# A change to a kernel

A Trainium2 kernel in raw Bass. Each change is traced through the code before it is run; then its result is given, and at the end why.

## The inputs

From the reference program:

~~~python
D_MODEL = 1024
BATCH = 1
SEQ = 512
DEPTH = 2
CHUNK = 64
N_META = 16
PAD_FRONT = 128 - N_META
Q_BLOCK = 128
NORM_EPS = 1e-6
NEG_INF = -1e30
A_HEADS = 8
A_DIM = 64
IDX_HEADS = 8
IDX_DIM = 64
IDX_SCALE = (IDX_DIM ** -0.5) * (IDX_HEADS ** -0.5)
TOPK_MAX = 256
B_HEADS = 4
B_DK = 64
B_DV = 128
GLA_GATE_RANK = 16
GLA_TAU = 16.0
C_HEADS = 4
C_DK = 64
C_DV = 128
ROPE_BASE = 10000.0
D_HEADS = 8
D_DIM = 64
REL_BUCKETS = 32
REL_MAX_DIST = 128
SPLIT_AB = (A_HEADS * A_DIM, A_HEADS * A_DIM, A_HEADS * A_DIM, A_HEADS * A_DIM,
            IDX_HEADS * IDX_DIM, IDX_DIM, IDX_HEADS,
            B_HEADS * B_DK, B_HEADS * B_DK, B_HEADS * B_DV, B_HEADS * B_DV, GLA_GATE_RANK)
SPLIT_CD = (C_HEADS * C_DK, C_HEADS * C_DK, C_HEADS * C_DV, C_HEADS * C_DV,
            D_HEADS * D_DIM, D_HEADS * D_DIM, D_HEADS * D_DIM, D_HEADS * D_DIM)
W_AB = sum(SPLIT_AB)
W_CD = sum(SPLIT_CD)
MIX_AB = A_HEADS * A_DIM + B_HEADS * B_DV
N_EVEN = (DEPTH + 1) // 2
def setup_inputs(seed=0):
    out = dict(first_inputs(seed))
    for name, value in second_inputs(seed + 1).items():
        if name != "x":
            out[name + "_2"] = value
    return out
def setup_inputs(seed=0):
    import zlib
    import numpy as np
    out = dict(_drawn_inputs(seed))
    spreads = {}
    factors = {'rel_bias': 6.849,
     'a_q_a_norm_2': 8.0,
     'a_kv_a_norm_2': 6.006,
     'a_q_head_norm_2': 8.0,
     'a_k_head_norm_2': 8.0,
     'ffn2_norm_2': 8.0,
     'a_pool_scale_2': 7.666}
    for name, (base, spread) in spreads.items():
        noise = np.random.default_rng([zlib.crc32(name.encode()), seed]).standard_normal(out[name].shape)
        drawn = base * np.exp(spread * noise) if base else spread * noise
        out[name] = __import__('jax').numpy.asarray(drawn.astype(out[name].dtype))
    for name, factor in factors.items():
        out[name] = (out[name] * factor).astype(out[name].dtype)
    return out
~~~

## The kernel

This version passes the check below. Parts that the changes do not touch are left out, as marked.

~~~python
import numpy as np
import concourse.bass as bass
from concourse import mybir
from contextlib import ExitStack
F32 = mybir.dt.float32
F32R = mybir.dt.float32r
BF16 = mybir.dt.bfloat16
ALU = mybir.AluOpType
ACT = mybir.ActivationFunctionType
AX = mybir.AxisListType
P = 128
D = 1024
KT = D // P
SEQ = 512
META = 16
# ... lines 16 to 18 left out
NT = SEQ // P
# ... lines 20 to 30 left out
LH = 4
# ... lines 32 to 38 left out
QT, QN = KT // 2, SEQ // 2
# ... lines 40 to 45 left out
def shape_constants():
# ... lines 47 to 63 left out
    lg = np.log(1.0 - 2.0 ** (-5.0 - np.arange(LH)))
# ... lines 65 to 93 left out
def bucket_constants():
    rel = np.arange(BIAS_SPAN) - (T - 1)
    n = -rel
    ret = np.where(n < 0, 16, 0)
# ... lines 98 to 100 left out
    b = ret + np.where(n < 8, n, np.minimum(large, 15))
# ... lines 102 to 114 left out
        self.weight, self.rows, self.cols, self.evac, self.form, self.bank = weight, rows, cols, evac, form, bank
        self.kts = rows[1] // P
def weight_plan():
    blocks, first = [], {}
    def add(name, weight, layer, row0, nrows, col0, ncols, evac, form="F", bank=None):
        first[name] = len(blocks)
        for c in range(col0, col0 + ncols, BC):
            w = min(BC, col0 + ncols - c)
            n = (NT + (form == "T1")) if form[0] == "T" else -(-w // P) * (1 + (form == "H"))
            j = n * ((c - col0) // BC)
            blocks.append(Block((weight, layer), (row0, nrows), [(c, w, 0)], evac * n, form, bank[j:j + n] if bank else None))
    add("iq", "w_in_ab", 0, 0, D, 2048, 512, "A", "F", [0, 1, 2, 3])
    first["narrow"] = len(blocks)
    blocks.append(Block(("w_in_ab", 0), (0, D), [(2560, 64, 0), (2560, 64, 64), (4168, 16, 128), (4168, 16, 144), (2624, 8, 160)], "DD", "W", [0, 2]))
    add("bq", "w_in_ab", 0, 0, D, 2632, 256, "D", "W", [0, 2])
    add("bk", "w_in_ab", 0, 0, D, 2888, 256, "D", "W", [0, 2])
    add("bv", "w_in_ab", 0, 0, D, 3144, 512, "A", "T1", [0, 1, 2, 3, 0, 1, 2, 3, 0, 1])
    add("bg", "w_in_ab", 0, 0, D, 3656, 512, "D", "W", [2, 0, 2, 0])
# ... lines 133 to 139 stand in the diff
    add("ck", "w_in_cd", 0, 0, D, 256, 256, "D", "W", [2, 0])
    add("cv", "w_in_cd", 0, 0, D, 512, 512, "A", "T1", [2, 3, 0, 1, 2, 3, 0, 1, 2, 3])
    add("cg", "w_in_cd", 0, 0, D, 1024, 512, "D", "F", [0, 1, 2, 3])
    add("dk", "w_in_cd", 0, 0, D, 2048, 512, "D", "W", [0, 2, 4, 6])
    add("dq0", "w_in_cd", 0, 0, D, 1536, 256, "D", "F", [6, 7])
    add("dv0", "w_in_cd", 0, 0, D, 2560, 256, "A", "T1", [6, 7, 6, 7, 6])
# ... lines 146 to 151 left out
    first["second"] = len(blocks)
    def ffn(n, which, layer):
        first[f"ffn{n}"] = len(blocks)
# ... lines 155 to 166 left out
    first["mla_in"] = len(blocks)
# ... lines 168 to 184 left out
    for b in blocks:
        b.unit0 = unit
        for i, e in enumerate(b.evac):
# ... lines 188 to 192 left out
            taken = (bank, bank + 1) if b.form == "W" else (0, 1, 2) if b.form == "S" else (bank,)
# ... lines 194 to 201 left out
def evacs_before(b, engine):
    return sum(x[0] == engine for x in UNITS[:units_before(b)])
def bank_of(u):
    return UNITS[u][2]
LOW_BEFORE, HIGH_BEFORE, SEVENS = [0], [0], []
# ... lines 207 to 213 left out
def program(nc, inp, const_in, buckets_in, out, bias_line):
    ctx = ExitStack()
    sems = {}
    def S(name):
        if name not in sems:
            sems[name] = ctx.enter_context(nc.semaphore(name))
        return sems[name]
    ps = ctx.enter_context(nc.psum_tensor("ps", [P, 8, 512], F32))
# ... lines 222 to 228 left out
    XA, XB = 16512, 20736
# ... lines 230 to 238 left out
    ident = const("ident")
    xt = at("xt", S0, [P, NT, D])
# ... lines 241 to 248 left out
    agT = at("agT", 34096, [P, 4, T])
# ... lines 250 to 279 left out
    weighed = at("weighed", XA, [P, 512])
    factors = at("factors", XA + 512, [P, 512])
    bm = at("bm", 17536, [P, 2, T])
    mx = at("mx", 37552, [P, 2 + 2 * HEADS, 1])
    lg = at("lg", 41840, [P, 2, T])
    pt_first = at("pt_first", 42896, [P, 2, 5 * P])
    pt = at("pt", XB, [P, 4, 5 * P])
# ... lines 287 to 316 left out
    soft_square = at("soft_square", 51584, [P, 512])
# ... lines 318 to 325 left out
    GH = at("GH", GA + 40, [P, KT, SEQ], F32R)
    GL = at("GL", GB - 88, [P, KT, SEQ], F32R)
    both = at("both", 29744, [P, SEQ])
# ... lines 329 to 395 left out
    def load_block(sp, b):
        blk = BLOCKS[b]
        if b >= 2:
            sp.wait_ge(S("weights_low"), LOW_BEFORE[b - 1])
# ... lines 400 to 413 left out
    def seven_left(b, name, tile, extra):
# ... lines 415 to 417 left out
        return tile[:, b % 2, 0:QT, P:2 * P] if name == "S1" else extra[:, int(name[1]) - 2, :, :]
    def seven_both(name, k):
        if name[0] == "B":
            row, col = int(name[1]) - 1, int(name[2]) - 1
            c0 = (QT * row + k) * SEQ + QN * col
# ... lines 423 to 436 left out
    def seven_high(act, b):
# ... lines 438 to 440 left out
        for name in LEFT:
# ... lines 442 to 447 left out
            nc.scalar.activation(seven_left(b, name, wh, swh), seven_full(b, name), ACT.Copy).then_inc(S("weights_high"), 1)
    def seven_low(pool, b):
        for j, name in enumerate(LEFT):
            pool.wait_ge(S("weights_high"), HIGH_BEFORE[b] + j + 1)
            nc.gpsimd.tensor_tensor(seven_left(b, name, wl, swl), seven_full(b, name), seven_left(b, name, wh, swh).bitcast(F32),
                                    ALU.subtract).then_inc(S("weights_low"), 1)
# ... lines 454 to 460 stand in the diff
                pe.wait_ge(S("gate_copy"), 3 * n + ("S2", "S4", "S3").index(left) + 1)
            elif left == "A22":
                pe.wait_ge(S("gate_mid"), n + 1)
            if first and right[0] == "T":
                pe.wait_ge(S("formed_low"), 4 * f + T_ORDER.index(right) + 1)
            o = ps[:, ACCUMULATOR[j], :]
# ... lines 467 to 472 stand in the diff
                last.then_inc(S("unit_done"), 1)
            else:
                last.then_inc(S("gate_product"), 1)
    def seven_copy(act, b):
        n = SEVENS.index(b)
        for x, bank in enumerate((0, 1, 0)):
            act.wait_ge(S("gate_product"), 5 * n + x + 1)
            nc.scalar.activation(xs[x][:, :], ps[:, bank, :], ACT.Copy).then_inc(S("gate_copy"), 1)
    def seven_dve(dve, b, r):
        n, u = SEVENS.index(b), BLOCKS[b].unit0
        a, z = slice(0, QN), slice(QN, SEQ)
        add = lambda o, x, y: nc.vector.tensor_tensor(o, x, y, ALU.add)
# ... lines 485 to 499 left out
        nc.vector.tensor_tensor(sg[:, 0, z], ps[:, 1, a], r[:, z], ALU.mult).then_inc(S("evac_dve"), 1)
# ... lines 501 to 504 left out
        nc.vector.tensor_tensor(sg[:, 1, z], ps[:, 1, z], r[:, z], ALU.mult).then_inc(S("evac_dve"), 1)
# ... lines 506 to 509 left out
    def formed_sums_dve(dve, f, names):
# ... lines 511 to 513 left out
        for name in names:
            p0, p1, after = sums[name]
            dve.wait_ge(S("formed_base"), KT * f + (QT if name == "T1" else KT))
# ... lines 517 to 529 left out
    def split_high(act, b):
# ... lines 531 to 539 left out
        nc.scalar.activation(wh[:, b % 2, 0:k, 0:w], raw[:, b % 2, 0:k, 0:w], ACT.Copy).then_inc(S("weights_high"), 1)
    def split_first_high(act, h):
        ks = slice(4 * h, 4 * h + 4)
        act.wait_ge(S("raw_ready_0" if h else "raw_first"), 16)
        nc.scalar.activation(wh[:, 0, ks, :], raw[:, 0, ks, :], ACT.Copy).then_inc(S("weights_high" if h else "first_high"), 1)
    def split_low(pool, b):
# ... lines 546 to 549 left out
        if b:
            pool.wait_ge(S("weights_high"), HIGH_BEFORE[b + 1])
        k, w = BLOCKS[b].kts, blk_cols(b)
        for k0 in range(0, k, 2):
            if b == 0 and k0 % 4 == 0:
                pool.wait_ge(S("weights_high" if k0 else "first_high"), 1)
            ks = slice(k0, min(k, k0 + 2))
            nc.gpsimd.tensor_tensor(wl[:, b % 2, ks, 0:w], raw[:, b % 2, ks, 0:w], wh[:, b % 2, ks, 0:w].bitcast(F32), ALU.subtract).then_inc(S("weights_low"), 1)
    def wait_slot(pe, u):
        for v in UNITS[u][3]:
            e, n = UNITS[v][0:2]
            pe.wait_ge(S("evac_act" if e == "A" else "evac_dve"), n)
# ... lines 562 to 564 left out
        bank = bank_of(blk.unit0 + i)
# ... lines 566 to 583 left out
    def gemm_halves(pe, b, hi, lo, ready):
        blk = BLOCKS[b]
        pe.wait_ge(S("weights_low"), LOW_BEFORE[b + 1])
# ... lines 587 to 601 left out
    def unit_steps(pe, units, hi, lo):
        for b, i in units:
            wait_slot(pe, BLOCKS[b].unit0 + i)
            for k in range(BLOCKS[b].kts):
                if i == 0 and k % 2 == 0:
                    pe.wait_ge(S("weights_low"), low_count(b, k))
                gemm_k(pe, b, i, k, hi, lo)
                yield
    SUMS_AT = {"cd": (1, 3), "ffn0": (1, KT - 1)}
    def gemm(pe, b, hi, lo, ready=None, sums=None):
        blk = BLOCKS[b]
        for i in range(len(blk.evac)):
            wait_slot(pe, blk.unit0 + i)
            for k in range(blk.kts):
                if i == 0 and k % 2 == 0:
                    pe.wait_ge(S("weights_low"), low_count(b, k))
                if i == 0 and ready:
                    ready(k)
                gemm_k(pe, b, i, k, hi, lo)
                if sums and (i, k) == SUMS_AT.get(sums, (0, KT - 1)):
                    late_sum_pe(pe, sums)
# ... lines 623 to 632 left out
    def late_high(act, name, m):
# ... lines 634 to 638 left out
        else:
            act.wait_ge(S("evac_dve"), H_READY[name] + m + 1)
# ... lines 641 to 684 left out
    def late_sum_pe(pe, name):
# ... lines 686 to 697 left out
        last.then_inc(S("norm_summed"), 1)
    def late_root_act(act, name):
        i = tiles_before[name][0]
        act.wait_ge(S("norm_summed"), i + 1)
# ... lines 702 to 733 left out
    def lat_act(act, m):
        n = tiles_before["qlat"][1] + m
        act.wait_ge(S("evac_dve"), UNITS[BLOCKS[FIRST["mla_in"]].unit0 + LAT_UNIT[m]][1])
# ... lines 737 to 740 left out
    def lat_dve(dve, m):
# ... lines 742 to 746 left out
        acc = lat_squares[:, m // 3, :]
        if m in (0, 3):
            nc.vector.tensor_copy(acc, tmp[:, m % 2, 0:SEQ]).then_inc(S("square_added"), 1)
# ... lines 750 to 761 stand in the diff
        for which, n in ((0, 3 * P), (1, 2 * P)):
            nc.scalar.activation(rl[:, which * NT:(which + 1) * NT], ps[:, 4, which * NT:(which + 1) * NT], ACT.Sqrt, scale=-1.0 / n,
                                 bias=EPS).then_inc(S("norm_root"), 1)
    def lat_scale_dve(dve):
# ... lines 766 to 770 left out
    def chain_of(*gens):
        for g in gens:
            yield from g
# ... lines 774 to 780 left out
    def tri_const(kind):
        return (lambda p_: const("chunk_tri")) if kind == "gla" else (lambda p_: const("decay", 256 * p_, 256))
# ... lines 783 to 811 left out
    class Soft:
        def __init__(self, tag, tiles, q, k, v, width, scale, bias, off, lg, pt, weighed, factors, mx, gate, tile0, meta, banks, fill=None, between=None,
                     gate_ready=None, spare=None, one_bank=False, negated=False, pairs=False):
# ... lines 815 to 833 left out
        def parts(self, i):
            return 1 if self.one_bank or self.width(self.steps[i][0]) <= 512 else 2
# ... lines 836 to 848 left out
    def soft_pe(pe, A, ready):
        tg = A.tag
        ready(pe)
        N = len(A.steps)
        def scores(i):
            t, h = A.steps[i]
# ... lines 855 to 865 left out
                                            start=True, stop=True)
                    if x == parts - 1:
                        last.then_inc(S(tg + "_scores"), 1)
        def turn(i):
# ... lines 870 to 875 stand in the diff
                pe.wait_ge(S(tg + "_weighed"), i // HEADS)
            if A.meta and i >= 1:
                pe.wait_ge(S(tg + "_meta_out"), i)
            if A.meta:
                last = nc.tensor.transpose(ps[0:META, A.meta_at, 0:n], A.lg[0:n, i % 2, 0:META], ident[0:n, 0:n])
            k0 = META if A.meta else 0
            for j in range(t):
                last = nc.tensor.transpose(ps[:, A.turn_at[i % len(A.turn_at)], j * P:j * P + n], A.lg[0:n, i % 2, k0 + j * P:k0 + (j + 1) * P], ident[0:n, 0:n])
            last.then_inc(S(tg + "_probs_turned"), 1)
        def values(i):
            t, h = A.steps[i]
            c0, n = token_tile(t)
            ti, p_ = i // HEADS, h // 2
            if i + 1 >= A.skip:
                pe.wait_ge(S(tg + "_turned_out"), i + 2 - A.skip)
            if A.meta:
# ... lines 892 to 894 left out
            kts = ([0] if A.meta else []) + list(range(1, t + 1))
            for x, kt in enumerate(kts):
# ... lines 897 to 902 left out
        def spread(ti):
# ... lines 904 to 906 left out
            if A.meta:
# ... lines 908 to 929 left out
    def soft_dve(dve, A, ready):
# ... lines 931 to 933 left out
        def logits(i):
# ... lines 935 to 942 left out
            if A.negated:
                nc.vector.tensor_tensor_reduce(out=A.lg[0:n, i % 2, 0:w], in0=A.flat(i)[0:n, 0:w], in1=b, scale=A.scale(t, n, h), scalar=BIG,
                                               op0=ALU.add, op1=ALU.min, accum_out=A.mx[0:n, i % 2, :]).then_inc(S(tg + "_logits"), 1)
# ... lines 946 to 952 left out
            nc.vector.tensor_reduce(A.mx[0:n, i % 2, :], A.lg[0:n, i % 2, 0:w], AX.X, ALU.max, negate=True).then_inc(S(tg + "_max"), 1)
# ... lines 954 to 960 left out
        def invert(ti):
# ... lines 962 to 965 left out
            nc.vector.tensor_copy(A.factors[0:n, :].rearrange("p (h e) -> p h e", h=HEADS), r.broadcast_to([n, HEADS, HD])).then_inc(S(tg + "_recip"), 1)
# ... lines 967 to 1009 left out
    def soft_act(act, A, ready):
# ... lines 1011 to 1013 left out
        def exps(i):
# ... lines 1015 to 1022 left out
            nc.scalar.activation(A.lg[0:n, i % 2, 0:w], A.lg[0:n, i % 2, 0:w], ACT.Exp, bias=A.mx[0:n, i % 2, :], scale=-1.0 if A.negated else 1.0,
                                 accum_out=A.mx[0:n, x, :]).then_inc(S(tg + "_exp"), 1)
# ... lines 1025 to 1047 left out
    def ffn_act(act, f):
# ... lines 1049 to 1051 left out
        for b0, t0, pairs in ffn_blocks(f):
            if BLOCKS[b0].form == "S":
                seven_copy(act, b0)
            for p_ in range(pairs):
# ... lines 1056 to 1058 left out
                for i in range(2):
                    act.wait_ge(S("evac_dve"), UNITS[u + i][1])
# ... lines 1061 to 1076 left out
    def ffn_dve(dve, f):
# ... lines 1078 to 1080 left out
        for b0, t0, pairs in ffn_blocks(f):
            for p_ in range(pairs):
# ... lines 1083 to 1089 left out
                else:
                    for i in range(2):
# ... lines 1092 to 1094 left out
                        nc.vector.tensor_tensor(sg[:, i, :], ps[:, bank_of(u + i), :], r, ALU.mult).then_inc(S("evac_dve"), 1)
# ... lines 1096 to 1099 left out
                for i in range(2):
                    dve.wait_ge(S("unit_done"), u + i + 3)
                    up = ps[:, bank_of(u + 2 + i), :]
                    nc.vector.tensor_tensor(up, up, r, ALU.mult).then_inc(S("evac_dve"), 1)
                    dve.wait_ge(S("evac_dve"), UNITS[u + 2 + i][1])
# ... lines 1105 to 1109 left out
            for m in range(KT):
# ... lines 1111 to 1117 left out
                nc.vector.scalar_tensor_tensor(out=H[:, m, META:T], in0=ps[:, bank_of(u), :], scalar=0.5, in1=H[:, m, META:T],
                                               op0=ALU.mult, op1=ALU.add).then_inc(S("evac_dve"), 1)
# ... lines 1120 to 1127 left out
    def ffn_pe(pe, f):
        n2, l2, g2, gl2 = (lambda m: NH2[:, m, :]), (lambda m: NL2[:, m, :]), (lambda m: GH[:, m, :]), (lambda m: GL[:, m, :])
        for b0, t0, pairs in ffn_blocks(f):
            first = t0 == 0
# ... lines 1132 to 1140 left out
            for q in range(D // BC):
                gemm(pe, b0 + 2 * pairs + q, g2, gl2, (lambda k: pe.wait_ge(S("hidden_low"), low0 + k + 1)) if q == 0 else None)
    M_IN, Q_UP, KV_UP, P_OUT, M_OUT, F1 = (FIRST[n] for n in ("mla_in", "q_up", "kv_up", "out_pool", "mla_out", "ffn1"))
# ... lines 1144 to 1149 left out
    def out_pool_dve(dve, u):
        b, x = out_pool[u]
        dve.wait_ge(S("unit_done"), BLOCKS[b].unit0 + x + 1)
        nc.vector.tensor_tensor(H[:, u, META:T], ps[:, bank_of(BLOCKS[b].unit0 + x), :], H[:, u, META:T], ALU.add).then_inc(S("evac_dve"), 1)
# ... lines 1154 to 1166 left out
    def second_sp(sp):
# ... lines 1168 to 1172 left out
        for b in range(FIRST["second"] + 2, len(BLOCKS)):
            load_block(sp, b)
            if b == M_IN:
                sp.wait_ge(S("evac_dve"), evacs_before(M_IN, "D") - KT)
# ... lines 1177 to 1184 left out
    def second_act(act):
# ... lines 1186 to 1211 left out
        def q_square(j):
            act.wait_ge(S("evac_act"), evacs_before(P_OUT, "A"))
# ... lines 1214 to 1228 left out
        act.wait_ge(S("evac_act"), evacs_before(Q_UP, "A"))
# ... lines 1230 to 1259 left out
        for q in range(4):
            for j in range(3):
                b = C_IN + 3 * q + j
                if j == 2:
                    for i in range(2):
                        act.wait_ge(S("evac_dve"), UNITS[BLOCKS[b].unit0 + i][1])
# ... lines 1266 to 1319 left out
    def pool_dve(dve, g):
        dve.wait_ge(S("evac_dve"), evacs_before(Q_UP, "D") - 3 + g)
# ... lines 1322 to 1341 left out
    def second_dve(dve):
# ... lines 1343 to 1345 left out
        def in_evict(x):
# ... lines 1347 to 1350 left out
            nc.vector.tensor_tensor(dst, ps[0:n, bank_of(u), :], rstd[0:n, 0:SEQ], ALU.mult).then_inc(S("evac_dve"), 1)
# ... lines 1352 to 1385 left out
        for q in range(4):
            for i in range(2):
# ... lines 1388 to 1391 left out
                nc.vector.tensor_tensor(gcb[:, i, :], ps[:, bank_of(u - 2), :], rsq[:, :], ALU.mult).then_inc(S("evac_dve"), 1)
            for i in range(2):
# ... lines 1394 to 1397 left out
                dve.wait_ge(S("evac_dve"), UNITS[u - 2][1])
                nc.vector.tensor_tensor(cu[:, i, 2:SEQ + 2], gcb[:, i, :], ps[:, bank_of(u), :], ALU.mult).then_inc(S("evac_dve"), 1)
                dve.wait_ge(S("evac_dve"), UNITS[u][1])
# ... lines 1401 to 1406 left out
            for i in range(2):
# ... lines 1408 to 1412 left out
                nc.vector.tensor_tensor(tmp[:, i, 0:SEQ], cy[:, i, :], ps[:, bank_of(u), :], ALU.mult).then_inc(S("evac_dve"), 1)
# ... lines 1414 to 1419 left out
            dve.wait_ge(S("out_turned"), g + 1)
            nc.vector.tensor_copy(xo[:, t, k0 * P:(k0 + 4) * P], ps[:, 4 + g % 4, :]).then_inc(S("out_copied"), 1)
    def second_pe(pe):
        ffn_pe(pe, 0)
# ... lines 1424 to 1435 stand in the diff
        for g in range(4):
            gemm(pe, KV_UP + g, kh_, kl_)
        pe.wait_ge(S("side_in"), 160)
        pe.wait_ge(S("pooled"), 4)
# ... lines 1440 to 1443 left out
        for g in range(3):
            gemm(pe, Q_UP + g, qh, ql)
        def heads_pe(n):
# ... lines 1447 to 1452 left out
            for g in range(2):
                for h in range(4):
                    last = nc.tensor.transpose(ps[0:MQK, 4 + 2 * (n % 2) + g, h * P:(h + 1) * P], x[:, 4 * g + h, :], ident)
                last.then_inc(S("head_turned"), 1)
        pool_steps = unit_steps(pe, out_pool, g2, gl2)
        def pool_unit():
            for _ in range(4):
                next(pool_steps)
# ... lines 1461 to 1463 left out
        pe.wait_ge(S("evac_act"), evacs_before(P_OUT, "A"))
# ... lines 1465 to 1479 left out
        pe.wait_ge(S("evac_dve"), evacs_before(M_OUT, "D"))
# ... lines 1481 to 1487 left out
        for b in range(CV_OUT, CV_OUT + 4):
            gemm(pe, b, g2, gl2, (lambda k: pe.wait_ge(S("conv_low"), k + 1)) if b == CV_OUT else None)
        ffn_pe(pe, 3)
        for g in range(2 * NT):
# ... lines 1492 to 1494 left out
            for k in range(4):
                if g < 2:
                    pe.wait_ge(S("evac_dve"), UNITS[len(UNITS) - KT + k0 + k][1])
                last = nc.tensor.transpose(ps[:, 4 + g % 4, k * P:(k + 1) * P], H[:, k0 + k, META + t * P:META + (t + 1) * P], ident)
            last.then_inc(S("out_turned"), 1)
    OG = FIRST["out_gla"]
    og = [(OG + q, i) for q in range(4) for i in range(2)]
    def steps_in(units):
        return sum(BLOCKS[b].kts for b, i in units)
    AV, AG = FIRST["av"], FIRST["ag"]
    av_units = [(AV + q, i) for q in range(2) for i in range(NT + 1)]
    ag = [(AG + q, i) for q in range(2) for i in range(2)]
# ... lines 1507 to 1517 left out
    def dsa_evict_dve(dve, n):
        b, x = dsa_units[n]
        u = BLOCKS[b].unit0 + x
        if b < OG:
            ab_dve(dve, b, x)
        else:
            j = 2 * (b - OG) + x
            dve.wait_ge(S("unit_done"), u + 1)
            nc.vector.tensor_tensor(halves(H[:, j, :], T), banks(bank_of(u), T), halves(H[:, j, :], T), ALU.add).then_inc(S("evac_dve"), 1)
    def dsa_evict_act(act, n):
        b, x = dsa_units[n]
        if x == 1 and b < OG:
            ab_act(act, b, 0)
            ab_act(act, b, 1)
            if b == OG - 1:
# ... lines 1533 to 1536 left out
    def dsa_between(eng, i):
        if eng is dve_e[0] and i <= LATE_ROUNDS:
            next(dsa.rounds, None)
        for n, end in enumerate(DSA_ENDS):
            if eng is act_e[0]:
                if end == i - 1:
                    dsa_evict_act(eng, n)
                if end == i - 2 and dsa_units[n] == (OG - 1, 1):
                    split_high(eng, OG + 1)
            elif end == i - 1:
                dsa_evict_dve(eng, n)
        if eng is dve_e[0] and i == 7:
            eng.wait_ge(S("unit_done"), BLOCKS[ag[-1][0]].unit0 + ag[-1][1] + 1)
            step(eng, nc.vector.memset(pt[:, :, 4 * P:5 * P], 0.0))
    dsa = Soft("dsa", [0, 1, 2, 3, 4],
# ... lines 1552 to 1558 stand in the diff
            pe_e[0].wait_ge(S("evac_dve"), evacs_before(FIRST["out_dsa"], "D"))
    def units_of(name):
        b = FIRST[name]
        n = {"aq": 2, "ak": 2, "av": 2, "ag": 2, "bv": 2, "bg": 2, "iq": 2}.get(name, 1)
        return [(b + q, i) for q in range(n) for i in range(len(BLOCKS[b].evac))]
    PAIRS = HEADS // 2
    def strip_of(h, at_, n, w):
        a = strip[0:n, h, T - 1 - at_:T - at_]
        return bass.AP(a.tensor, a.offset, [list(a.ap[0]), [-1, w]])
# ... lines 1568 to 1572 left out
        if t == 0:
            return strip_of(h, 400, n, w)
        dve.wait_ge(S("bias_masked"), i - HEADS + 1)
        return bm_of(i)[0:n, 0:w]
# ... lines 1577 to 1582 stand in the diff
        pe.wait_ge(S("evac_act"), evacs_before(FIRST["bv"], "A"))
        pe.wait_ge(S("evac_dve"), 1)
        for n in range(NT * PAIRS):
            j, p_ = n // PAIRS, n % PAIRS
# ... lines 1587 to 1595 left out
            next(steps)
            next(steps)
            if n == 0:
                pe.wait_ge(S("evac_dve"), 2)
                for j in range(NT):
                    last = nc.tensor.matmul(ps[:, 2, j * 8:(j + 1) * 8], baw[32:40, META + j * P:META + (j + 1) * P], ident[32:40, 32:40],
# ... lines 1602 to 1701 left out
    def ab_act(act, b, i):
# ... lines 1703 to 1716 left out
        elif name in ("ag", "bg"):
            g = {"ag": agT, "bg": bgT}[name][:, m, :]
            act.wait_ge(S("evac_dve"), UNITS[u][1])
# ... lines 1720 to 1722 left out
    def ab_dve(dve, b, i):
# ... lines 1724 to 1729 left out
        if name == "aq":
            c = slice(m % 2 * halfT, (m % 2 + 1) * halfT)
            nc.vector.scalar_tensor_tensor(out=aqT[:, m // 2, c], in0=ps[:, bank_of(u), 0:halfT], scalar=HD ** -0.5, in1=rstd[:, c],
                                           op0=ALU.mult, op1=ALU.mult).then_inc(S("evac_dve"), 1)
            return
        if name == "ak":
            c = slice(m % 2 * halfT, (m % 2 + 1) * halfT)
            nc.vector.tensor_tensor(akT[:, m // 2, c], ps[:, bank_of(u), 0:halfT], rstd[:, c], ALU.mult).then_inc(S("evac_dve"), 1)
# ... lines 1738 to 1740 left out
        nc.vector.scalar_tensor_tensor(out=halves(dst, T), in0=banks(bank_of(u), T, n), scalar=HD ** -0.5 if name == "bq" else 1.0,
                                       in1=halves(rstd[0:n, :], T), op0=ALU.mult, op1=ALU.mult).then_inc(S("evac_dve"), 1)
    def cd_name(b):
        return [n for n in ("cq", "ck", "cv", "cg", "dk", "dq0", "dv0", "dg0", "dq1", "dv1", "dg1", "out_ret") if FIRST[n] <= b][-1]
    def cd_act(act, b, i):
        name = cd_name(b)
        u = BLOCKS[b].unit0 + i
        if name in ("cv", "dv0", "dv1"):
# ... lines 1749 to 1751 left out
            dst, c0 = {"cv": (cv, BC * (b - FIRST["cv"])), "dv0": (dv, 0), "dv1": (dv, BC)}[name]
            nc.scalar.activation(dst[0:n, i, c0:c0 + BC], ps[0:n, bank_of(u), 0:BC], ACT.Copy, scale=rtok[0:n, i:i + 1]).then_inc(S("evac_act"), 1)
        elif name in ("cg", "dg0", "dg1"):
            g = cgT[:, 2 * (b - FIRST["cg"]) + i, :] if name == "cg" else dgT[:, 2 * int(name[-1]) + i, :]
            act.wait_ge(S("evac_dve"), UNITS[u][1])
# ... lines 1757 to 1759 left out
    def cd_dve(dve, b, i):
        name = cd_name(b)
        u = BLOCKS[b].unit0 + i
        if name in ("cv", "dv0", "dv1"):
            return
        dve.wait_ge(S("unit_done"), u + 1)
        if name == "out_ret":
            m = 2 * (b - FIRST["out_ret"]) + i
            nc.vector.tensor_tensor(H[:, m, META:T], ps[:, bank_of(u), :], H[:, m, META:T], ALU.add).then_inc(S("evac_dve"), 1)
        elif name in ("ck", "dk"):
            dst = {"ck": ckT, "dk": dkT}[name][:, 2 * (b - FIRST[name]) + i, :]
            nc.vector.scalar_tensor_tensor(out=halves(dst, T), in0=banks(bank_of(u), T), scalar=HD ** -0.5 if name == "ck" else 1.0,
                                           in1=halves(rstd[:, :], T), op0=ALU.mult, op1=ALU.mult).then_inc(S("evac_dve"), 1)
        else:
            dst, m = {"cq": (cqT, 0), "cg": (cgT, 2 * (b - FIRST["cg"])), "dq0": (dqT, 0), "dq1": (dqT, 2), "dg0": (dgT, 0), "dg1": (dgT, 2)}[name]
            nc.vector.scalar_tensor_tensor(out=dst[:, m + i, :], in0=ps[:, bank_of(u), :], scalar=HD ** -0.5 if name in ("dq0", "dq1") else 1.0,
                                           in1=rstd[:, META:T], op0=ALU.mult, op1=ALU.mult).then_inc(S("evac_dve"), 1)
    C0 = FIRST["cq"]
# ... lines 1778 to 1784 stand in the diff
        return (SB_FILL[f - 1][1] if f else []) + SB_FILL[f][0]
    def rotate_pe(pe):
        pe.wait_ge(S("evac_dve"), evacs_before(FIRST["cv"], "D"))
# ... lines 1788 to 1818 left out
    class Linear:
        def __init__(self, tag, q_state, q_in, k_in, kf, kh, v, mask, decay, state, att, ob, stat, gate, tile0, prefix, center, zeta, off, junk, fill, act_unit, dve_unit, ksteps=None):
# ... lines 1821 to 1824 left out
            self.ksteps = [steps_in(x) for x in fill] if ksteps is None else ksteps
            self.first = 0 if prefix else 2
# ... lines 1827 to 1829 left out
    def chunks_of(i):
        return 1 if LSTEPS[i][0] in (0, NT) else 2
    def states_after(i):
        return sum(chunks_of(x) for x in range(i + 1))
# ... lines 1834 to 1840 stand in the diff
        for t in range(NT + 1):
            c0, n = token_tile(t)
            if t >= 4:
                for _ in range(fill):
                    next(steps)
                pe.wait_ge(S(L.tag + "_keys_out"), t - 3)
            for p_ in range(2):
                last = nc.tensor.transpose(ps[0:n, 4 + t % 4, p_ * P:(p_ + 1) * P], L.kf[:, p_, c0:c0 + n], ident)
# ... lines 1849 to 1860 left out
    def lin_turn(pe, L, t):
        n = token_tile(t)[1]
        k = t - L.tiles_off
        pe.wait_ge(S(L.tag + "_normed"), k + 1)
        if k:
            pe.wait_ge(S(L.tag + "_gated"), k)
# ... lines 1867 to 1874 stand in the diff
            c0, n = token_tile(t)
            k = i - L.first
            if k >= 0:
                if k:
# ... lines 1879 to 1889 left out
            else:
                for ci in range(chunks_of(i)):
                    last = nc.tensor.matmul(ps[:, 2 + 3 * ci, 0:256], L.kh[ci * CH:(ci + 1) * CH, t, p_ * P:(p_ + 1) * P],
                                            L.v[ci * CH:(ci + 1) * CH, t, p_ * 256:(p_ + 1) * 256], start=True, stop=True)
# ... lines 1894 to 1906 stand in the diff
                lin_turn(pe, L, t - 1)
            pe.wait_ge(S(tg + "_att_out"), k + 1)
            if k:
                pe.wait_ge(S(tg + "_out_read"), k)
# ... lines 1911 to 1936 left out
    def lin_dve(dve, L, also=None):
# ... lines 1938 to 1959 left out
        for i in range(L.first, NL_):
# ... lines 1961 to 1971 left out
            if p_ == 1 and L.center:
                dve.wait_ge(S(tg + "_out_read"), i - L.first + 1)
# ... lines 1974 to 1978 left out
    def lin_act(act, L):
        tg = L.tag
        for i in range(L.first, NL_):
# ... lines 1982 to 1987 left out
            act.wait_ge(S(tg + "_out"), i - L.first + 1)
# ... lines 1989 to 1994 left out
            if p_ == 1:
                if k >= 1:
                    lin_high(act, L, t - 1)
                act.wait_ge(S(tg + "_out_read"), i - L.first + 1)
# ... lines 1999 to 2015 left out
    def sb_pe(pe, steps):
# ... lines 2017 to 2092 left out
        for f in range(PHASES):
# ... lines 2094 to 2102 left out
            first, second = steps_in(SB_FILL[f][0]), steps_in(SB_FILL[f][1])
            sooner, between = SB_SOONER.get(f, (0, 0))
# ... lines 2105 to 2113 left out
    SB_SOONER = {0: (3, 3), 2: (0, 4), 4: (0, 3)}
# ... lines 2115 to 2156 left out
                gate_mul(dve, "ret", NT - ret.tiles_off, ps[:, 5, :], ret.gate, NT, ret.off)
# ... lines 2158 to 2173 left out
                    gate_low(dve, "ret", NT - ret.tiles_off, ret.tile0, NT, ret.off)
# ... lines 2175 to 2234 left out
    def out_tail_dve(dve, b0, wide, after):
        for m in range(KT):
# ... lines 2237 to 2242 left out
            ins.then_inc(S("evac_dve"), 1)
# ... lines 2244 to 2255 left out
    def _(sp):
# ... lines 2257 to 2260 left out
        for t in range(NT):
            sp.dma_start(xt[:, t, :], inp["x"][0, t * P:(t + 1) * P, :]).then_inc(S(f"x_in_{t}"), 16)
# ... lines 2263 to 2286 left out
    def _(pool):
        for b in range(OG + 1):
            split_low(pool, b)
        for i in range(HEADS, 5 * HEADS):
# ... lines 2291 to 2299 left out
            if i == 3 * HEADS:
                pool.wait_ge(S("unit_done"), units_before(OG))
# ... lines 2302 to 2308 left out
    def _(act):
# ... lines 2310 to 2370 left out
    def _(dve):
# ... lines 2372 to 2376 left out
        nc.vector.tensor_copy(H[:, :, 0:META], ps[:, 4, 0:KT * META].rearrange("p (k n) -> p k n", k=KT)).then_inc(S("h_done"), 1)
        for t in range(NT):
            dve.wait_ge(S("turned_in"), 2 * t + 2)
            nc.vector.tensor_copy(H[:, 0:4, META + t * P:META + (t + 1) * P], ps[:, 4 + (2 * t + 1) % 4, :].rearrange("p (k n) -> p k n", k=4)).then_inc(S("h_done"), 1)
# ... lines 2381 to 2383 left out
        nc.vector.tensor_copy(H[:, 4:8, META + t * P:META + (t + 1) * P], ps[:, 4 + (2 * t + 2) % 4, :].rearrange("p (k n) -> p k n", k=4)).then_inc(S("h_done"), 1)
# ... lines 2385 to 2397 left out
        for n, _ in enumerate(topk_steps(dve, (0, 1))):
# ... lines 2399 to 2412 left out
        for _ in range(2 * TOPK // 8 - 2 * len(gla.ksteps) - LATE_ROUNDS):
# ... lines 2414 to 2422 left out
        for b in range(C0, FIRST["dq0"]):
# ... lines 2424 to 2427 left out
            for i in range(len(BLOCKS[b].evac)):
                cd_dve(dve, b, i)
        lin_dve(dve, ret)
# ... lines 2431 to 2434 left out
    def _(pe):
        pe_e[0] = pe
        n1, l1 = (lambda m: NH1[:, m, :]), (lambda m: NL1[:, m, :])
        nx, lx = (lambda m: NH1[:, m, META:T]), (lambda m: NL1[:, m, META:T])
        pe.wait_ge(S("const_in"), 32)
        for k in range(KT):
            last = nc.tensor.transpose(ps[:, 4, k * META:(k + 1) * META], xm[:, k * P:(k + 1) * P], ident[0:META, 0:META])
        last.then_inc(S("turned_in"), 1)
        for g in range(2 * NT):
# ... lines 2444 to 2451 left out
            for k in range(4):
                last = nc.tensor.transpose(ps[:, 4 + (g + 1) % 4, k * P:(k + 1) * P], xt[:, t, (k0 + k) * P:(k0 + k + 1) * P], ident)
            last.then_inc(S("turned_in"), 1)
        pe.wait_ge(S("rows_in"), 16 * len(ROWS))
        nc.tensor.transpose(ps[:, 0, 0:NROWS], rows[:, :], ident[0:NROWS, 0:NROWS]).then_inc(S("gain_turned"), 1)
        pe.wait_ge(S("bias_in"), 32)
        pe.wait_ge(S("h_done"), NT)
# ... lines 2459 to 2464 stand in the diff
            for b in range(2):
                for k in ks:
                    if k % 2 == 0:
                        pe.wait_ge(S("weights_low"), low_count(b, k))
                    ready(k)
                    for i in range(2):
                        gemm_k(pe, b, i, k, nx, lx)
        late_sum_pe(pe, "ab")
        gemm(pe, FIRST["narrow"], n1, l1)
        pe.wait_ge(S("bias_rows"), 2)
        pe.wait_ge(S("norm_root"), roots_before["ab"] + 1)
        index_pe(pe, unit_steps(pe, bq + bk, n1, l1))
        for b in range(FIRST["bv"], FIRST["aq"]):
            if b == FIRST["bv"] + 1:
                pe.wait_ge(S("gla_scaled"), 1)
                steps = unit_steps(pe, [(b, i) for i in range(NT + 1)], n1, l1)
                keys_pe(pe, gla, steps, KT)
                for _ in steps:
# ... lines 2483 to 2492 stand in the diff
            next(dense)
        lin_turn(pe, gla, NT)
        for _ in range(steps_in(av_units[NT + 1:])):
            next(dense)
        pe.wait_ge(S("gla_gated"), NT + 1)
        pe.wait_ge(S("evac_act"), evacs_before(FIRST["ag"], "A"))
        def dsa_fill(i):
            if i == 6:
                pe.wait_ge(S("gla_mix_low"), NT + 1)
            for _ in range(DSA_KSTEPS[i]):
                next(dense)
        dsa.fill = dsa_fill
        soft_pe(pe, dsa, lambda e: None)
        gemm_halves(pe, OG + 4, lambda m: MH[:, m, :], lambda m: ML[:, m, :], lambda e, h: e.wait_ge(S("dsa_mix_low"), NT + 1 if h else 3))
        for b in range(OG + 5, OG + 8):
            gemm(pe, b, lambda m: MH[:, m, :], lambda m: ML[:, m, :])
        n1, l1 = (lambda m: NH1[:, m, :]), (lambda m: NL1[:, m, :])
        nx, lx = (lambda m: NH1[:, m, META:T]), (lambda m: NL1[:, m, META:T])
        for b in range(C0, FIRST["dq0"]):
# ... lines 2512 to 2514 left out
            elif b == FIRST["cg"]:
                pe.wait_ge(S("rotary_done"), 4)
                steps = unit_steps(pe, [(b, i) for i in range(2)], nx, lx)
                keys_pe(pe, ret, steps, 4)
                for _ in steps:
                    pass
                continue
            elif b == FIRST["dk"] + 1:
                pe.wait_ge(S("ret_keys_out"), NT + 1)
            hi, lo = (nx, lx) if BLOCKS[b].form == "F" else (n1, l1)
            gemm(pe, b, hi, lo, late_ready(pe, "cd") if b == C0 else None, "cd" if b == C0 else None)
# ... lines 2526 to 2532 stand in the diff
        pe.wait_ge(S("mask_in"), 1)
        sb_pe(pe, chain_of(unit_steps(pe, dg0 + dq1, nx, lx), unit_steps(pe, dv1, n1, l1), unit_steps(pe, dg1, nx, lx),
                           ret_mixed(unit_steps(pe, oret, lambda m: MHr[:, m, :], lambda m: MLr[:, m, :]))))
        for b in range(C_OUT, C_OUT + 4):
            gemm(pe, b, lambda m: MHs[:, m, :], lambda m: MLs[:, m, 0:SEQ], (lambda k: pe.wait_ge(S("sb_mix_low"), k + 1)) if b == C_OUT else None)
        second_pe(pe)
    return ctx
def kernel(**inputs):
# ... lines 2541 to 2553 left out
    with program(nc, inp, [inp[f"const{i}"] for i in range(4)], inp["buckets"], out, bias_line):
        pass
    r = run(nc, [arrays], core_ids=[0])
    return r.results[0]["out_0"]
~~~

## The check

Each version is built for the chip and then run in the instruction-level simulator with its race detector on. The run must end, and the outputs must be finite and agree with the reference within bounds. A version can fail by a data race, a semaphore race, a deadlock, NaN or inf, wrong values, a read of memory that it has not written, or a refusal by the build. The simulator fills memory that was never written with NaN and refuses most reads of bytes that still belong to an earlier tile.

## Change 1, to the kernel above

~~~diff
--- before.py
+++ after.py
@@ -133,7 +133,7 @@
     add("aq", "w_in_ab", 0, 0, D, 0, 512, "D", "H", [6, 7] * 4)
     add("ak", "w_in_ab", 0, 0, D, 512, 512, "D", "H", [6, 7] * 4)
     add("av", "w_in_ab", 0, 0, D, 1024, 512, "A", "T1", [6, 7, 0, 1, 6, 7, 0, 1, 6, 7])
-    add("ag", "w_in_ab", 0, 0, D, 1536, 512, "D", "W", [5, 5, 5, 5])
+    add("ag", "w_in_ab", 0, 0, D, 1536, 512, "D", "W", [5, 2, 5, 2])
     add("out_gla", "w_out_ab", 0, D // 2, D // 2, 0, D, "D", "W", [5] * 8)
     add("out_dsa", "w_out_ab", 0, 0, D // 2, 0, D, "D", "W", [0, 5, 2, 0, 4, 6, 0, 2])
     add("cq", "w_in_cd", 0, 0, D, 0, 256, "D", "F", [0, 1])
@@ -454,7 +454,7 @@
     def seven_pe(pe, b, f, first):
         u, n = BLOCKS[b].unit0, SEVENS.index(b)
         for j, (left, right) in enumerate(zip(LEFT, RIGHT)):
-            pe.wait_ge(S("weights_low"), LOW_BEFORE[b] + j + 1)
+            pe.wait_ge(S("weights_high"), HIGH_BEFORE[b] + j + 1)
             if left == "A11":
                 wait_slot(pe, u)
             elif left in ("S2", "S4", "S3"):
@@ -467,6 +467,8 @@
             for k in range(QT):
                 nc.tensor.matmul(o.rearrange("p (a b) -> p a b", a=2) if right[0] == "B" else o, seven_left(b, left, wh, swh)[:, k, :], seven_both(right, k),
                                  start=left in ("A11", "S1", "A12") and k == 0, stop=False, skip_group_check=True)
+            pe.wait_ge(S("weights_low"), LOW_BEFORE[b] + j + 1)
+            for k in range(QT):
                 last = nc.tensor.matmul(o[:, 0:QN], seven_left(b, left, wl, swl)[:, k, :], seven_high_part(right, k),
                                         start=False, stop=k == QT - 1, skip_group_check=True)
             if left in ("A12", "A22"):
@@ -750,12 +752,15 @@
         else:
             dve.wait_ge(S("square_added"), n)
             nc.vector.tensor_tensor(acc, acc, tmp[:, m % 2, 0:SEQ], ALU.add).then_inc(S("square_added"), 1)
-    def lat_sum_pe(pe):
+    def lat_sum_pe(pe, steps):
+        next(steps)
         pe.wait_ge(S("square_added"), tiles_before["kvlat"][1] + 2)
         for which in range(2):
             for t in range(NT):
                 last = nc.tensor.matmul(ps[:, 4, which * NT + t:which * NT + t + 1], lat_squares[:, which, t * P:(t + 1) * P], const("minus_one", 0, 1),
                                         start=True, stop=True)
+                if t % 2:
+                    next(steps)
             last.then_inc(S("norm_summed"), 1)
     def lat_root_act(act):
         act.wait_ge(S("norm_summed"), tiles_before["kvlat"][0] + 1)
@@ -870,6 +875,8 @@
             t, h = A.steps[i]
             c0, n = token_tile(t)
             pe.wait_ge(S(tg + "_exp"), i + 1)
+            if A.meta and i == A.skip:
+                pe.wait_ge(S("evac_dve"), evacs_before(OG, "D"))
             if i >= len(A.turn_at) + A.skip:
                 pe.wait_ge(S(tg + "_turned_out"), i + 1 - len(A.turn_at) - A.skip)
             if i % HEADS == 2 and i > HEADS:
@@ -1424,12 +1431,14 @@
         n2, l2, g2, gl2 = (lambda m: NH2[:, m, :]), (lambda m: NL2[:, m, :]), (lambda m: GH[:, m, :]), (lambda m: GL[:, m, :])
         for b in range(M_IN, M_IN + 4):
             gemm(pe, b, n2, l2, late_ready(pe, "mla") if b == M_IN else None, "mla" if b == M_IN else None)
-        lat_sum_pe(pe)
+        steps = unit_steps(pe, [(M_IN + 4, i) for i in range(2)], n2, l2)
+        lat_sum_pe(pe, steps)
         pe.wait_ge(S("evac_dve"), UNITS[BLOCKS[M_IN].unit0 + 3][1])
         for t in range(NT):
             last = nc.tensor.transpose(ps[:, 5, t * ROPE:(t + 1) * ROPE], kr[:, t * P:(t + 1) * P], ident[0:ROPE, 0:ROPE])
         last.then_inc(S("kr_turned"), 1)
-        gemm(pe, M_IN + 4, n2, l2)
+        for _ in steps:
+            pass
         qh, ql = (lambda m: lath[:, m, :]), (lambda m: latl[:, m, :])
         kh_, kl_ = (lambda m: lath[:, 3 + m, :]), (lambda m: latl[:, 3 + m, :])
         pe.wait_ge(S("norm_low"), tiles_before["kvlat"][1] + 2)
@@ -1552,7 +1561,7 @@
                lambda h, c0, n: aqT[(h % 2) * HD:(h % 2) * HD + HD, h // 2, c0:c0 + n],
                lambda h, c0, n: akT[(h % 2) * HD:(h % 2) * HD + HD, h // 2, c0:c0 + n],
                lambda kt, h: av[:, kt, h * HD:(h + 1) * HD],
-               lambda t: META + P * t, lambda t, n, h: -1.0, None, 0, lg, pt, weighed, factors, mx, agT, 0, True, ((0, 5), (2, 7), 3, (4, 4)),
+               lambda t: META + P * t, lambda t, n, h: -1.0, None, 0, lg, pt, weighed, factors, mx, agT, 0, True, ((0, 5), (2, 3), 7, (4, 4)),
                None, dsa_between, lambda e: e.wait_ge(S("gate_silu"), 8), lambda i: dsa_spare(i), negated=True, pairs=True)
     def dsa_spare(i):
         if i == 4 * HEADS:
@@ -1577,6 +1586,7 @@
     dsa.bias = dsa_bias
     halfT = T // 2
     bq, bk, aq, ak = (units_of(n) for n in ("bq", "bk", "aq", "ak"))
+    GLA_EARLY = 5
     GLA_KSTEPS = [14, 14, 14, 14, 12, 12, 12, 12, 12, 12]
     GLA_FILL = [[x for n, x in enumerate(aq + ak) if sum(GLA_KSTEPS[:i]) < 8 * (n + 1) <= sum(GLA_KSTEPS[:i + 1])] for i in range(len(GLA_KSTEPS))]
     def index_pe(pe, steps):
@@ -1778,7 +1788,8 @@
     C_OUT = FIRST["out_sb"]
     dq0, dv0, dg0, dq1, dv1, dg1 = (units_of(n) for n in ("dq0", "dv0", "dg0", "dq1", "dv1", "dg1"))
     oret = [(FIRST["out_ret"] + q, i) for q in range(4) for i in range(2)]
-    RET_FILL = [[dq0[0]], [dq0[1]], [dv0[0]], [dv0[1]], [dv0[2]], [dv0[3]], [dv0[4]], []]
+    RET_KSTEPS = [0, 0, 8, 8, 8, 7, 7, 6, 6, 6]
+    RET_FILL = [[x for n, x in enumerate(dq0 + dv0) if sum(RET_KSTEPS[:i]) < 8 * (n + 1) <= sum(RET_KSTEPS[:i + 1])] for i in range(len(RET_KSTEPS))]
     SB_FILL = [([dg0[0]], [dg0[1]]), ([dq1[0], dq1[1]], []), ([], [dv1[0]]), (dv1[1:4], [dv1[4]]),
                ([], [dg1[0]]), ([dg1[1], oret[0]], [oret[1]]), ([oret[2]], [oret[3]]), (oret[4:6], oret[6:8])]
     def sb_between(f):
@@ -1834,7 +1845,7 @@
     def state_of(i, ci):
         return states_after(i - 1) + 1 if ci else states_after(i - 2)
     ret = Linear("ret", cqx, cqT, ckT, ckT, kh1, cv, tri_const("ret"), lambda p_, c: const("chunk_decay", p_, 1), state1, att1, ob1, stat1, cgT,
-                 0, False, True, True, META, soft_square, [[], []] + RET_FILL, cd_act, cd_dve)
+                 0, False, True, True, META, soft_square, RET_FILL, cd_act, cd_dve, RET_KSTEPS)
     gla = Linear("gla", bqT, bqT, bkT, e3, kh, bv, tri_const("gla"), lambda p_, c: dec[:, p_, c:c + 1], state, att, ob, stat, bgT,
                  4, True, False, False, 0, junk, GLA_FILL, ab_act, ab_dve, GLA_KSTEPS)
     def keys_pe(pe, L, steps, fill):
@@ -1867,8 +1878,10 @@
         for q in range(4):
             last = nc.tensor.transpose(ps[:, 5, q * P:q * P + n], L.ob[0:n, t % 2, q * P:(q + 1) * P], ident[0:n, 0:n])
         last.then_inc(S(L.tag + "_turned"), 1)
-    def lin_pe(pe, L, steps):
+    def lin_pe(pe, L, steps, taken=(0,), between=()):
         tg = L.tag
+        ksteps = list(L.ksteps)
+        ksteps[L.first] -= sum(taken) + sum(between)
         pe.wait_ge(S(tg + "_keys_out"), NT + 1)
         def begin(i):
             t, p_ = LSTEPS[i]
@@ -1894,13 +1907,15 @@
             last.then_inc(S(tg + "_contrib"), 1)
         for i in range(L.first + 1):
             begin(i)
+            for _ in range(between[i] if i < len(between) else 0):
+                next(steps)
         for i in range(L.first, NL_):
             t, p_ = LSTEPS[i]
             c0, n = token_tile(t)
             k = i - L.first
             if i + 1 < NL_:
                 begin(i + 1)
-            for _ in range(L.ksteps[i]):
+            for _ in range(ksteps[i]):
                 next(steps)
             if p_ and t - L.tiles_off >= 1:
                 pe.wait_ge(S(tg + "_state"), states_after(min(i + 1, NL_ - 1)))
@@ -2459,6 +2474,8 @@
         pe.wait_ge(S("h_done_act"), NT - 1)
         nc.tensor.matmul(ps[0:HEADS, 5, :], rb[:, :], onehot[:, 0:512], start=True, stop=True)
         nc.tensor.matmul(ps[0:HEADS, 6, 0:BIAS_SPAN - 512], rb[:, :], onehot[:, 512:BIAS_SPAN], start=True, stop=True).then_inc(S("bias_line_ps"), 1)
+        for n in range(3):
+            nc.tensor.matmul(ps[:, 7, :], ident, xt[:, n, 0:512], start=True, stop=True)
         pe.wait_ge(S("gain_done"), 1)
         ready = late_ready(pe, "ab")
         for ks in (range(0, 4), range(4, KT)):
@@ -2483,10 +2500,13 @@
                     pass
                 continue
             gemm(pe, b, n1, l1)
+        steps = unit_steps(pe, aq + ak, n1, l1)
+        for _ in range(GLA_EARLY):
+            next(steps)
         pe.wait_ge(S("gla_scaled"), 3)
         pe.wait_ge(S("evac_act"), evacs_before(FIRST["bg"], "A"))
         pe.wait_ge(S("evac_dve"), evacs_before(FIRST["aq"], "D"))
-        lin_pe(pe, gla, unit_steps(pe, aq + ak, n1, l1))
+        lin_pe(pe, gla, steps, [GLA_EARLY])
         dense = chain_of(unit_steps(pe, av_units + ag, n1, l1),
                          unit_steps(pe, og, lambda m: MH[:, 4 + m, :], lambda m: ML[:, 4 + m, :]))
         for _ in range(steps_in(av_units[:NT + 1])):
@@ -2526,7 +2546,7 @@
         pe.wait_ge(S("rotary_done"), 5)
         pe.wait_ge(S("evac_act"), evacs_before(FIRST["dv0"], "A"))
         pe.wait_ge(S("evac_dve"), evacs_before(FIRST["dq0"], "D"))
-        lin_pe(pe, ret, chain_of(unit_steps(pe, dq0, nx, lx), unit_steps(pe, dv0, n1, l1)))
+        lin_pe(pe, ret, chain_of(unit_steps(pe, dq0, nx, lx), unit_steps(pe, dv0, n1, l1)), between=(2, 2))
         def ret_mixed(gen):
             pe.wait_ge(S("ret_mix_low"), NT)
             yield from gen
~~~

### Trace

1. Inventory, in diff order.
- `ag` plan: banks `[5,5,5,5]` become `[5,2,5,2]`. Form "W" takes `(bank, bank + 1)`, so 5,6 and 2,3.
- `seven_pe`: waits on `weights_high`, issues the high products, then waits on `weights_low` for the low products.
- `lat_sum_pe`: takes `steps` and interleaves `M_IN + 4` product steps with the sums in bank 4.
- `turn(i)`: a new wait on `evac_dve` when `A.meta and i == A.skip`.
- `second_pe`: the generator replaces `gemm(pe, M_IN + 4, ...)`.
- `dsa`: banks `(2,7),3` become `(2,3),7`.
- `GLA_EARLY = 5`; `RET_KSTEPS` and a computed `RET_FILL`; the `ret` arguments.
- `lin_pe`: `taken`, `between` and a local `ksteps`.
- PE start: three new matmuls of `ident` with `xt[:, n, 0:512]` into `ps[:, 7, :]`.
- Five `aq` steps are issued before the `gla` waits; the `ret` call passes `between=(2, 2)`.

2. `seven_pe`. The high products read `seven_left(b, left, wh, swh)`, written by ScalarE in `LEFT` order with one `weights_high` each, so `HIGH_BEFORE[b] + j + 1` covers piece j. The low products read `wl`/`swl` after `LOW_BEFORE[b] + j + 1`. The accumulation starts only in the high loop at k == 0 for "A11", "S1" and "A12", and `stop` stays on the last low product. The second loop redefines k from 0 to QT-1, and `last` is set there. This closes.

3. `lat_sum_pe` step count. One step is taken first, then two per `which` (t = 1 and t = 3), five in all. Two units of 8 k-steps hold 16 if `kts` is 8 (rows D), and `for _ in steps` drains the other 11. None is lost. Each sum is a single start/stop matmul in bank 4. The bank of `M_IN + 4` is in an omitted part of the plan, so a collision with bank 4 or 5 cannot be decided here.

4. `RET_KSTEPS`. The sum is 0+0+8+8+8+7+7+6+6+6 = 56. `dq0` has 2 units and `dv0` has 5, at 8 steps each: 56. Running sums are 0, 0, 8, 16, 24, 31, 38, 44, 50, 56. Units therefore fall at i = 2, 3, 4, none at 5, then 6, 7, 8, 9: all seven appear once. `L.first` is 2, so `ksteps[2]` = 8 - 0 - 4 = 4. `begin(0)` and `begin(1)` are followed by 2 steps each, and after i = 2 the total is 8 as before. The schedule agrees with the eviction list.

5. `gla`. `GLA_KSTEPS` sums to 128 = 16 units of 8. `first` is 0 with a prefix, so `ksteps[0]` = 14 - 5 = 9, and the five early steps restore 14.
Question: is bank 6 free for `aq` unit 0 at that point? `keys_pe` put key transposes in banks 4 + t % 4, so t = 2 used bank 6. The wait `_keys_out >= NT + 1` now stands after the five steps, inside `lin_pe`. `wait_slot` knows only units. Whether an intervening `bv` or `bg` wait implies the keys' evacuation depends on omitted VectorE and ScalarE order. It stays open.

6. `dsa`. Questions: who still uses banks 2, 3 and 7, and can the new wait be met? `ag` now also writes 2,3, and `(2,3)` now serves a role of the softmax. The added wait requires all `ag` evictions by VectorE. These are issued in `dsa_between` as `DSA_ENDS` dictates, after steps fed by `DSA_KSTEPS`. `ag` must be complete by the time VectorE passes i == 7. The values of `skip`, `DSA_ENDS` and `DSA_KSTEPS` are omitted, so a cycle can be neither shown nor excluded. It lies far later than the start of the kernel.

7. The new start-up matmuls. Who last read bank 7? The input transposes write `ps[:, 4 + (g + 1) % 4, ...]` for g = 0..7, giving banks 5, 6, 7, 4, 5, 6, 7, 4. Bank 7 is written at g = 2 and g = 6. VectorE reads first halves from `4 + (2 * t + 1) % 4`: t = 0 bank 5, t = 1 bank 7, t = 2 bank 5, t = 3 bank 7.

8. Counting `h_done`. The META copy gives 1, then t = 0 gives 2, t = 1 gives 3, t = 2 gives 4, t = 3 gives 5, and the final copy from bank 4 gives 6. PE waits `pe.wait_ge(S("h_done"), NT)`, which is 4. At 4 the bank 5 reader of t = 2 has finished, which suits the old matmul into bank 5. The ScalarE second halves use banks 6, 4, 6 for t = 0..2, and `h_done_act >= 3` covers bank 6. The fifth `h_done`, the t = 3 copy out of bank 7, is not covered by either.

9. Does another wait order them? Between g = 7 and the new matmuls PE waits on `rows_in` and `bias_in` (DMA counts), `h_done` 4 and `h_done_act` 3. `gain_done` and everything in `late_ready` come after the new loop. The omitted waits inside the transpose loop guard reuse: g = 6 needs the t = 1 reader of bank 7, and g = 7 needs the earlier reader of bank 4. No printed wait reaches 5. VectorE's t = 3 copy waits only on `turned_in >= 8`, which g = 6 supplies, so it may run at any time after that, including under the three matmuls.

10. Consequence. `nc.tensor.matmul(ps[:, 7, :], ident, xt[:, n, 0:512], start=True, stop=True)` overwrites all 512 columns of bank 7 with rows of x while `tensor_copy(H[:, 0:4, META + 3P : META + 4P], ps[:, 7, :])` may still be reading it. The Trainium skill's PSUM page says a TensorE write and a VectorE access to one bank and quadrant at the same time is a collision that hardware neither arbitrates nor stalls. The preceding fp32 matmuls may give VectorE time to finish, but time is not an order. The operands themselves are legal: `ident` and `xt` are both in SBUF, and the output is one 2 KiB bank.

11. Other uses of the new data. Nothing printed reads the product before another start; `aq` restarts bank 7 later. The values do no harm except through the t = 3 read.

12. Weighing. The unordered pair on bank 7 follows from printed counts (4 waited, 5 needed) and lies at the start of the program, before the open points on bank 6 and the `dsa` wait. The race detector should report PE's write of bank 7 against VectorE's read for token tile 3. An omitted stronger wait in the transpose loop would be an escape, and it would make the printed `h_done` wait redundant. The forecast is a data race.

Verdict before the run: it fails with a data race (chance of passing: 10 in 100).

### Result

The version failed with a data race.

~~~text
PsumBankConflict: PSUM bank conflict (core 0): PE WRITE(ps) and the earlier DVE READ(ps) both use PSUM bank 7, partitions 0-31, and nothing orders them: the earlier instruction is DVE instruction #8 and engine PE is only synchronized with DVE instructions through #7.
Prior Instruction I-5340 : DVE TensorCopy wait:S[turned_in]>=8 out=[dt.float32@H_49_set+400:[[4224, 128], [528, 4], [1, 128]]] in=[dt.float32@ps_set+3584:[[4096, 128], [1, 512]]]  update:S[h_done]++1
Current Instruction I-9801 :  PE Matmult out=[dt.float32@ps_set+3584:[[4096, 128], [1, 512]]] in=[dt.float32@xt_58_set:[[4096, 128], [1, 512]], dt.float32@K0_53_set:[[512, 128], [1, 128]]] start_tensor_calc=True stop_tensor_calc=True tile_size=(128, 128) tile_position=(0, 0) 
~~~

## Trying a fix

Steps 8 and 9 found this fault: DVE instruction #8, the `tensor_copy` behind `turned_in` >= 8, makes the fifth `h_done`, while PE, synchronized through #7, waits for `NT` = 4. The bank 7 matmuls need a wait for `NT + 1`, placed after the bias products, which do not need it.

~~~diff
--- before.py
+++ after.py
@@ -2475,4 +2475,5 @@
         nc.tensor.matmul(ps[0:HEADS, 5, :], rb[:, :], onehot[:, 0:512], start=True, stop=True)
         nc.tensor.matmul(ps[0:HEADS, 6, 0:BIAS_SPAN - 512], rb[:, :], onehot[:, 512:BIAS_SPAN], start=True, stop=True).then_inc(S("bias_line_ps"), 1)
+        pe.wait_ge(S("h_done"), NT + 1)
         for n in range(3):
             nc.tensor.matmul(ps[:, 7, :], ident, xt[:, n, 0:512], start=True, stop=True)
~~~

VectorE's last read of bank 7 now precedes the three matmuls. That copy needs only `turned_in` >= 8, which PE has already supplied, so the wait cannot close a cycle; the sixth `h_done` follows in order on the same engine. Open risks are a later writer over `xt`, bank 6 for the early `aq` steps, the bank of `M_IN + 4`, and the new `dsa` wait and banks. All rest on left-out lines, but a pass is likely. Chance of passing: 80 in 100.

The patched version passed the check.

The patched version passed, so PE's wait for the fifth `h_done` orders the bank 7 pair in the simulator; it was not run on a chip. The patch cures the fault and keeps all three matmuls. The listed risks named left-out lines as their ground, and none drew a report. No hunk was tested alone.

## Why change 1 failed

The deciding rule is in the Trainium skill's PSUM page: accesses by two engines to one bank and quadrant must be ordered, whether or not anybody reads the value that is written.

Before the change, PE's next writes after the input transposes were the transpose of `rows` in bank 0 and the bias products in banks 5 and 6. No printed PE write reached bank 7 at that point, so the weaker wait on `h_done` was enough.

On a chip the PSUM page says overlap raises `PSUM_COLLISION` and colliding reads return wrong data. An overwrite before the read would also spoil H. Whether the timing overlaps there was not run.

The trace in hindsight. Steps 7 to 9 decided it, and they hold.

Step 9 leaned on omitted waits inside the transpose loop; the message settles that none covered the t = 3 copy. Steps 3, 5 and 6 left doubts on omitted lines: the `M_IN + 4` bank, bank 6 under the early `aq` steps, and the `dsa` wait. The failing run did not settle them. The patched version keeps all three and ran to the end without a report in the simulator, which settles nothing about a chip.

To carry over. When a matmul is added, even one whose product nobody reads, take the bank and quadrants it writes, find the last access to them, read or write, on each other engine, and count whether the waits already issued on PE reach that access's increment.
